# A change to a kernel

A Trainium2 kernel in Tile for eight cores. Each change is traced through the code before it is run; then its result is given, and at the end why.

## The inputs

From the reference program:

~~~python
D_MODEL = 2048
BATCH = 1
SEQ = 256
DEPTH = 1
PLE_DIM = 256
HGRN_HEADS = 8
HGRN_HEAD_DIM = 128
HGRN_WIDTH = HGRN_HEADS * HGRN_HEAD_DIM
HGRN_CHUNK = 64
MOBA_HEADS = 8
MOBA_HEAD_DIM = 128
MOBA_WIDTH = MOBA_HEADS * MOBA_HEAD_DIM
MOBA_BLOCK = 256
MOBA_TOPK = 3
MOBA_QBLOCK = 64
ROPE_THETA = 10000.0
N_GROUPS = 4
EXPERTS_PER_GROUP = 8
N_EXPERTS = N_GROUPS * EXPERTS_PER_GROUP
TOPK_IN_GROUP = 2
D_EXPERT = 512
MOE_ROW_BLOCK = 128
IN_COLS = 4 * HGRN_WIDTH + 3 * MOBA_WIDTH + 2 * D_MODEL
EPS = 1e-6
NEG_INF = -1e30
kernel_name = "hybrid_hgrn2_moba_hmoe_block"
_drawn_inputs = setup_float32
def setup_float32(seed: int = 0) -> dict:
    key = jax.random.key(0)
    ks = jax.random.split(key, 20)
    f32 = jnp.float32
    nrm = lambda k, shape, s: jax.random.normal(k, shape, f32) * s
    gain = lambda k, shape: 1.0 + 0.02 * jax.random.normal(k, shape, f32)
    return {
        "x": nrm(ks[0], (BATCH, SEQ, D_MODEL), 1.0),
        "p": nrm(ks[1], (DEPTH, BATCH, SEQ, PLE_DIM), 1.0),
        "norm_mix_g": gain(ks[2], (DEPTH, D_MODEL)),
        "w_in": nrm(ks[3], (DEPTH, D_MODEL, IN_COLS), D_MODEL ** -0.5),
        "hgrn_lb_raw": nrm(ks[4], (DEPTH + 1, HGRN_WIDTH), 0.5),
        "hgrn_norm_g": gain(ks[5], (DEPTH, HGRN_HEAD_DIM)),
        "w_up_hgrn": nrm(ks[6], (DEPTH, HGRN_WIDTH, D_MODEL), HGRN_WIDTH ** -0.5),
        "w_up_moba": nrm(ks[7], (DEPTH, MOBA_WIDTH, D_MODEL), MOBA_WIDTH ** -0.5),
        "w_out": nrm(ks[8], (DEPTH, D_MODEL, D_MODEL), D_MODEL ** -0.5),
        "norm_ffn_g": gain(ks[9], (DEPTH, D_MODEL)),
        "w_router_group": nrm(ks[10], (DEPTH, D_MODEL, N_GROUPS), D_MODEL ** -0.5),
        "w_router_expert": nrm(ks[11], (DEPTH, D_MODEL, N_EXPERTS), D_MODEL ** -0.5),
        "w_exp_gate": nrm(ks[12], (DEPTH, N_EXPERTS, D_MODEL, D_EXPERT), D_MODEL ** -0.5),
        "w_exp_up": nrm(ks[13], (DEPTH, N_EXPERTS, D_MODEL, D_EXPERT), D_MODEL ** -0.5),
        "w_exp_down": nrm(ks[14], (DEPTH, N_EXPERTS, D_EXPERT, D_MODEL), D_EXPERT ** -0.5),
        "norm_ple_g": gain(ks[15], (DEPTH, D_MODEL)),
        "w_ple_gate": nrm(ks[16], (DEPTH, D_MODEL, D_MODEL), D_MODEL ** -0.5),
        "w_ple_proj": nrm(ks[17], (DEPTH, PLE_DIM, D_MODEL), PLE_DIM ** -0.5),
        "norm_final_g": gain(ks[18], (D_MODEL,)),
    }
def setup_float32(seed=0):
    import zlib
    import numpy as np
    out = dict(_drawn_inputs(seed))
    spreads = {}
    factors = {'hgrn_norm_g': 3.319, 'norm_ple_g': 49.601, 'norm_final_g': 8.09, 'norm_ffn_g': 2.817}
    for name, (base, spread) in spreads.items():
        noise = np.random.default_rng([zlib.crc32(name.encode()), seed]).standard_normal(out[name].shape)
        drawn = base * np.exp(spread * noise) if base else spread * noise
        out[name] = __import__('jax').numpy.asarray(drawn.astype(out[name].dtype))
    for name, factor in factors.items():
        out[name] = (out[name] * factor).astype(out[name].dtype)
    return out
def setup_inputs():
    return {k: jnp.asarray(v).astype(jnp.bfloat16) for k, v in setup_float32(0).items()}
~~~

## The kernel

This version passes the check below. Parts that the changes do not touch are left out, as marked.

~~~python
import numpy as np
from contextlib import ExitStack
import concourse.bass as bass
import concourse.tile as tile
from concourse import mybir
from concourse.libnrt import PhysicalAddress, get_dma_mask_from_physical, logical_to_physical_core_id
BF = mybir.dt.bfloat16
H16 = mybir.dt.float16
F32 = mybir.dt.float32
U8 = mybir.dt.uint8
I8 = mybir.dt.int8
I32 = mybir.dt.int32
A = mybir.ActivationFunctionType
O = mybir.AluOpType
AX = mybir.AxisListType
ET = mybir.EngineType
ALL8 = ("core_a", "core_b", "hbm")
GROUPS = [list(range(8))]
EPS = 1e-6
RK = 2.5247633
RS = RK * RK / 256.0
D = 2048
STEP = 32
NLE = "natural_log_exp_and_others"
EXPSET = "exp_and_others"
def input_shard_spec():
    return {
        "hgrn_lb_raw": (None, ALL8),
        "w_up_hgrn": (None, None, ALL8),
        "w_up_moba": (None, None, ALL8),
        "w_out": (None, None, ALL8),
        "norm_ffn_g": (None, ALL8),
        "w_router_group": (None, ALL8, None),
        "w_router_expert": (None, ALL8, None),
        "w_exp_gate": (None, ALL8, None, None),
        "w_exp_up": (None, ALL8, None, None),
        "w_exp_down": (None, ALL8, None, None),
        "norm_ple_g": (None, ALL8),
        "w_ple_gate": (None, None, ALL8),
        "w_ple_proj": (None, None, ALL8),
        "norm_final_g": (ALL8,),
    }
def _trig():
    inv = (10000.0 ** (-np.arange(64, dtype=np.float32) / np.float32(64))).astype(np.float32)
    ang = inv.astype(np.float64)[:, None] * np.concatenate([16.0 * np.arange(16), np.arange(16)])[None, :]
    return np.concatenate([np.cos(ang), np.sin(ang)], 1).astype(np.float32)
def kernel(tc, ins, outs):
    nc = tc.nc
    trig_d = nc.inline_tensor(_trig(), name="cst_trig")
    pid = nc.partition_id()
    V, S, G, T, SP = nc.vector, nc.scalar, nc.gpsimd, nc.tensor, nc.sync
    w_in = ins["w_in"][0]
    with ExitStack() as ctx:
        ctx.enter_context(nc.allow_non_contiguous_dma("small parameter loads"))
# ... lines 55 to 57 left out
        def ps(shape, dt=F32):
            return pp.tile(shape, dt, name="ps", tag="ps")
        def sb(name, shape, dt=F32, tag=None, bufs=None):
            if tag is None:
                return mp.tile(shape, dt, name=name)
            return mp.tile(shape, dt, name=name, tag=tag, bufs=bufs or 1)
        def tmp(name, shape=(128, 256), dt=F32):
            return mp.tile(list(shape), dt, name=name, tag="t1", bufs=8)
        def big(name, tag, dt, pat, **kw):
            n = 4160 if dt in (BF, H16) else 2080
            t = mp.tile([128, n], dt, name=name, tag=tag)
            return t[:, 0:n - n // 65].rearrange(pat, **kw)
        dmas = []
        def wload(srcs, shape, sub=None, into=None, grain=512):
            t = wp.tile([128] + shape, BF, name="w", tag="w") if into is None else into
            dsts = [t[:]] if sub is None else sub(t)
            for d_, s_ in zip(dsts, srcs):
                n_ = d_.shape[1]
                m_ = max(1, n_ * d_.shape[2] // grain)
                for h_ in range(m_):
                    r_ = slice(h_ * n_ // m_, (h_ + 1) * n_ // m_)
                    i_ = SP.dma_start(out=d_[:, r_], in_=s_[:, r_])
                    ahead = (7 if grain == 512 else 4)
                    if len(dmas) >= ahead:
                        tc.add_manual_dep(
# ... lines 83 to 86 left out
                    dmas.append(i_)
            return t
        def allgather(stream, send, recv, pat="R p f -> S p R f", behind=None):
            with tc.collective(replica_groups=GROUPS, shared_outs=[recv], sems=1, stream=stream) as cc:
                (r,) = cc.sems
                inc = cc.remote_dma_broadcast_einops(recv, send, remote_sem=r, repeat=pat)
                if behind is not None:
                    tc.add_manual_dep(cc.last_trigger.ins, behind.ins.name,
                                      mybir.DependencyInfo(mybir.DependencyClass.NoSync, mybir.DependencyReason.SCHED_ONLY),
                                      reason="the smaller exchange first")
                cc.wait_inc(r, inc, acquire=[recv])
            return cc.last_trigger
        def alltoall(stream, send, recv):
            with tc.collective(replica_groups=GROUPS, shared_outs=[recv], sems=1, stream=stream) as cc:
                (r_,) = cc.sems
                inc = cc.remote_dma_broadcast_einops(recv, send, remote_sem=r_, rearrange="R p S f -> S p R f")
                cc.wait_inc(r_, inc, acquire=[recv])
        def to_rank0(stream, pairs):
            with tc.collective(replica_groups=GROUPS, shared_outs=[recv for _, recv in pairs], sems=len(pairs), stream=stream) as cc:
                for arm in tc.SwitchCoreId([ET.Pool], n=256):
                    rank = arm.logical % 8
                    to = logical_to_physical_core_id(arm.logical - rank, arm.node_id_4, trn_type="TRN2")
                    pa, mask = PhysicalAddress.from_phys(to), get_dma_mask_from_physical(arm.pa.phys, to)
                    for (send, recv), sem in zip(pairs, cc.sems):
                        cc.remote_dma(recv[:, rank, :], send, remote_sem=sem, pid=pa.pnc, routing_id=pa.rid, dma_engine_mask=mask)
                        if rank == 0:
                            n = 0
                            for k in range(8):
                                src = logical_to_physical_core_id(arm.logical + k, arm.node_id_4, trn_type="TRN2")
                                n += bin(get_dma_mask_from_physical(src, to)).count("1")
                            cc.wait_inc(sem, n, acquire=[recv])
        def swap(stream, send, recv):
            with tc.collective(replica_groups=GROUPS, shared_outs=[recv], sems=1, stream=stream) as cc:
                (r,) = cc.sems
                for arm in tc.SwitchCoreId([ET.Pool], n=256):
                    rank = arm.logical % 8
                    to = logical_to_physical_core_id(arm.logical - rank + (rank ^ 1), arm.node_id_4, trn_type="TRN2")
                    pa, mask = PhysicalAddress.from_phys(to), get_dma_mask_from_physical(arm.pa.phys, to)
                    cc.remote_dma(recv, send, remote_sem=r, pid=pa.pnc, routing_id=pa.rid, dma_engine_mask=mask)
                    back = get_dma_mask_from_physical(to, arm.pa.phys)
                    cc.wait_inc(r, bin(back).count("1"), acquire=[recv])
        def halves(ap, j):
            return ap.rearrange("p (c j) -> p j c", j=2)[:, j, :]
        def kp(ap):
            return ap.rearrange("(k p) c -> p k c", p=128)
        ctx.enter_context(tc.manual_schedule(engines={ET.PE, ET.Activation, ET.DVE, ET.SP}))
        x_sb = big("x_sb", "B0", BF, "p (a d) -> p a d", a=2)
# ... lines 134 to 137 left out
        S.dma_start(out=rows[0:16, :], in_=ins["norm_mix_g"][0].rearrange("(k p) -> k p", p=128))
        S.dma_start(out=rows[17:19, :], in_=ins["hgrn_lb_raw"][:, :])
        S.dma_start(out=rows[16:17, :], in_=ins["hgrn_norm_g"][:, :])
        turn = sb("turn", [64, 64])
        S.dma_start(out=turn[:], in_=trig_d[:, :])
        diff = sb("diff", [128, 128], I32, tag="t1", bufs=8)
        G.iota(diff[:], pattern=[[1, 128]], base=0, channel_multiplier=-1)
        identb_, trib_, rotb_ = (sb(nm, [128, 128], BF) for nm in ("identb", "trib", "rotb"))
        V.tensor_scalar(out=identb_[:], in0=diff[:], scalar1=0.0, scalar2=None, op0=O.is_equal)
        V.tensor_scalar(out=trib_[:], in0=diff[:], scalar1=0.0, scalar2=None, op0=O.is_gt)
        identb, trib, rotb = identb_[:], trib_[:], rotb_[:]
        srow, tcol = (sb(nm, [128, 128], I32, tag="t1", bufs=8) for nm in ("srow", "tcol"))
        G.iota(srow[:], pattern=[[0, 128]], base=0, channel_multiplier=1)
        G.iota(tcol[:], pattern=[[1, 128]], base=0, channel_multiplier=0)
        iota_ = sb("iota_", [128, 32], BF)
        V.tensor_copy(out=iota_[:], in_=tcol[:, 0:32])
        iotab = iota_[:]
        slot_i32 = sb("slot_i32", [128, 1], I32)
        V.tensor_scalar(out=slot_i32[:], in0=srow[:, 0:1], scalar1=31, scalar2=None, op0=O.bitwise_and)
        slot_i = sb("slot_i", [128, 1])
        V.tensor_copy(out=slot_i[:], in_=slot_i32[:])
        xbits = sb("xbits", [128, 128], I32, tag="t1", bufs=8)
        V.tensor_tensor(out=xbits[:], in0=srow[:], in1=tcol[:], op=O.bitwise_xor)
        xf = sb("xf", [128, 128], tag="t1", bufs=8)
        V.tensor_mul(out=xf[:], in0=xbits[:], in1=trib)
        V.tensor_scalar(out=xbits[:], in0=xf[:].bitcast(I32), scalar1=23, scalar2=None, op0=O.logical_shift_right)
        cstm = sb("cstm", [128, 8, 128], U8)
        V.tensor_copy(out=cstm[:, 0, :], in_=identb)
# ... lines 166 to 168 left out
        V.tensor_scalar(out=neg[:], in0=diff[:], scalar1=-64.0, scalar2=None, op0=O.is_equal)
        V.scalar_tensor_tensor(out=rotb, in0=diff[:], scalar=64.0, in1=neg[:], op0=O.is_equal, op1=O.subtract)
        own_, oth_, pair_ = pid % 2, (pid + 1) % 2, (pid // 2) * 256
        def pair_cols(base):
            return [wload([kp(w_in[kk * 1024:(kk + 1) * 1024, bass.ds(pair_ + base, 256)])], [8, 256], grain=1024) for kk in range(2)]
        w_fq = pair_cols(oth_ * 1024)
        w_vg = pair_cols(own_ * 1024 + 2048)
# ... lines 176 to 193 left out
        G.tensor_copy(out=identf[:], in_=identb)
        identh = sb("identh", [128, 128], H16)
        G.tensor_copy(out=identh[:], in_=identb)
        ehot_ = sb("ehot", [128, 4], BF)
        G.affine_select(out=ehot_[:], in_=onesb[:, 0:4], pattern=[[-32, 4]], compare_op=O.is_ge, fill=0.0, base=0, channel_multiplier=1)
        G.affine_select(out=ehot_[:], in_=ehot_[:], pattern=[[32, 4]], compare_op=O.is_ge, fill=0.0, base=31, channel_multiplier=-1)
        ehot = ehot_[:]
        twice = sb("twice", [64, 2, 64], H16)
        G.tensor_copy(out=twice[:], in_=identb[0:64, 0:64].unsqueeze(1).to_broadcast([64, 2, 64]))
        causal = sb("causal", [128, 128])
        G.tensor_scalar(out=causal[:], in0=trib, scalar1=-1e30, scalar2=None, op0=O.mult)
# ... lines 205 to 208 left out
        ca, cb, sa, sb_ = (turn[:, 16 * i:16 * i + 16] for i in range(4))
        for i, (terms, op) in enumerate(((((ca, cb), (sa, sb_)), O.subtract), (((sa, cb), (ca, sb_)), O.add))):
            for part, (u_, v_) in zip(parts_, terms):
                G.tensor_tensor(out=part[:].rearrange("p (a b) -> p a b", a=16), in0=u_.unsqueeze(2).to_broadcast([64, 16, 16]),
                                in1=v_.unsqueeze(1).to_broadcast([64, 16, 16]), op=O.mult)
            G.tensor_tensor(out=trigf[:, 256 * i:256 * i + 256], in0=parts_[0][:], in1=parts_[1][:], op=op)
        S.preload_act_table_set(NLE)
        ss0 = sb("ss0", [128, 2])
        jk = [sb("jk%d" % a, [128, D], BF, tag="B%d" % (4 + a)) for a in range(2)]
        S.activation(out=jk[0][:], in_=x_sb[:, 0, :], func=A.Square, accum_out=ss0[:, 0:1])
# ... lines 219 to 221 left out
        V.tensor_copy(out=par[:], in_=pr[:])
        g_mix, g_hn, lbr = par[:, 0:16], par[:, 16:17], par[:, 17:19]
        V.scalar_tensor_tensor(out=jk[1][:], in0=x_sb[:, 1, :], scalar=1.0, in1=x_sb[:, 1, :], op0=O.mult, op1=O.mult,
                               accum_out=ss0[:, 1:2])
# ... lines 226 to 238 left out
        V.tensor_sub(out=th[:], in0=lbr[:, 0:1], in1=lbr[:, 1:2])
        V.tensor_scalar(out=th[:], in0=th[:], scalar1=-80.0, scalar2=None, op0=O.max)
        for k4 in range(4):
            for k in range(4):
                kt = k4 * 4 + k
                S.activation(out=xh[:, kt, :], in_=pts[k4][:, k, :], func=A.Copy, scale=g_mix[:, kt:kt + 1])
            if k4 == 0:
                S.activation(out=rs[:], in_=ss0[:], func=A.Ln, scale=1.0 / D, bias=epsb[:, 0:1])
                S.activation(out=rs[:], in_=rs[:], func=A.Exp, scale=-0.5)
                S.activation(out=th[:], in_=th[:], func=A.Exp, scale=-1.0)
            for k in range(4):
                kt = k4 * 4 + k
                V.scalar_tensor_tensor(out=xl[:, kt, :], in0=pts[k4][:, k, :], scalar=g_mix[:, kt:kt + 1],
                                       in1=xh[:, kt, :], op0=O.mult, op1=O.subtract)
            if k4 == 0:
                for a in range(2):
                    V.tensor_scalar(out=dg[:, a, :], in0=identf[:], scalar1=rs[:, a:a + 1], scalar2=None, op0=O.mult)
        rows2 = sb("rows2", [2, 128], BF)
        S.dma_start(out=rows2[0:2, :], in_=ins["norm_ple_g"][0].rearrange("(k p) -> k p", p=128))
        gffn_b = sb("gffn_b", [128, 256], BF)
        grow = sb("grow", [1, 512], BF)
        S.dma_start(out=grow[:, 0:256], in_=ins["norm_ffn_g"][:, :])
        S.dma_start(out=grow[:, 256:512], in_=ins["norm_final_g"][:].rearrange("(a d) -> a d", a=1))
        S.dma_start(out=wr_b[:, 0:8], in_=ins["w_router_group"][0].rearrange("(p j) e -> p (j e)", j=2))
        S.dma_start(out=wr_b[:, 8:72], in_=ins["w_router_expert"][0].rearrange("(p j) e -> p (j e)", j=2))
        xo = sb("xo", [128, 2, 256], BF)
        G.tensor_copy(out=xo[:], in_=x_sb[:, :, bass.ds(pid * 256, 256)])
        S.preload_act_table_set(EXPSET)
        lb = sb("lb", [128, 1])
        V.tensor_scalar(out=lb[:], in0=th[:], scalar1=1.0, scalar2=None, op0=O.add)
        V.reciprocal(out=lb[:], in_=lb[:])
        hA = sb("hA", [128, 1])
        V.tensor_scalar(out=hA[:], in0=lb[:], scalar1=-0.5, scalar2=0.5, op0=O.mult, op1=O.add)
        hB = sb("hB", [128, 1])
        V.tensor_scalar(out=hB[:], in0=lb[:], scalar1=0.5, scalar2=0.5, op0=O.mult, op1=O.add)
        gn = sb("gn", [128, 1])
        V.tensor_scalar(out=gn[:], in0=g_hn, scalar1=0.5, scalar2=None, op0=O.mult)
        def projT(w, two, mid=None):
            p_ = ps([128, 256])
            for kt in range(16):
                T.matmul(p_[:], lhsT=w(kt), rhs=xh[:, kt, :], start=kt == 0, stop=kt == 15 and not two)
                if two:
                    T.matmul(p_[:], lhsT=w(kt), rhs=xl[:, kt, :], start=False, stop=kt == 15)
                if mid is not None:
                    mid(kt)
            return p_
        def pair_proj(w, two, blocks=(0, 1), p_=None, mid=None):
            p_ = ps([128, 512]) if p_ is None else p_
            for kt in range(16):
                for b in blocks:
                    w_ = w[kt // 8][:, kt % 8, b * 128:(b + 1) * 128]
                    o_, first, last = p_[:, b * 256:(b + 1) * 256], kt == 0 and b == blocks[0], kt == 15 and b == blocks[-1]
                    T.matmul(o_, lhsT=w_, rhs=xh[:, kt, :], start=first, stop=last and not two)
                    if two:
                        T.matmul(o_, lhsT=w_, rhs=xl[:, kt, :], start=False, stop=last)
                if kt == 7 and mid is not None:
                    mid()
            return p_
# ... lines 297 to 300 left out
        V.tensor_copy(out=rsB[:], in_=prb[:])
        cosR = sb("cosR", [128, 256], tag="cosR")
        sinR = sb("sinR", [128, 256])
        def flat(t):
            return t[:].rearrange("p k t -> p (k t)")
        def mine(t):
            return flat(t)[:, bass.ds(own_ * 256, 256)]
        def theirs(t):
            return flat(t)[:, bass.ds(oth_ * 256, 256)]
        def share(stream, p_, both, recv):
            z = tmp("z_" + stream)
            V.tensor_mul(out=z[:], in0=p_[:, bass.ds(oth_ * 256, 256)], in1=rsB[:])
            swap(stream, z[:], recv[:])
            V.tensor_mul(out=mine(both), in0=p_[:, bass.ds(own_ * 256, 256)], in1=rsB[:])
# ... lines 315 to 317 left out
        def gate_z(p_, name):
            z = tmp(name)
            V.tensor_mul(out=z[:], in0=p_[:], in1=rsB[:])
            return z
        def tanh_half(z, name, out=None):
            t_ = tmp(name) if out is None else out
            S.activation(out=t_[:] if out is None else out, in_=z, func=A.Tanh, scale=0.5)
            return t_
        t_fq = sb("t_fq", [128, 2, 256], tag="x1")
        S.activation(out=mine(t_fq), in_=mine(z_fq), func=A.Tanh, scale=0.5)
        S.activation(out=theirs(t_fq), in_=r_fq[:], func=A.Tanh, scale=0.5)
        V.tensor_copy(out=theirs(z_fq), in_=r_fq[:])
        zq = z_fq[:, 1, :]
        fg = tmp("fg")
        V.tensor_scalar(out=fg[:], in0=t_fq[:, 0, :], scalar1=hA[:, 0:1], scalar2=hB[:, 0:1], op0=O.mult, op1=O.add)
        V.tensor_scalar(out=fg[:], in0=fg[:], scalar1=1e-19, scalar2=None, op0=O.max)
        kk_ = sb("kk", [128, 256], tag="kk")
        V.tensor_scalar(out=kk_[:], in0=fg[:], scalar1=-1.0, scalar2=1.0, op0=O.mult, op1=O.add)
        kk16 = sb("kk16", [128, 256], H16, tag="kk16")
        G.tensor_copy(out=kk16[:], in_=kk_[:])
        q2 = sb("q2", [128, 256], tag="q2")
        V.scalar_tensor_tensor(out=q2[:], in0=t_fq[:, 1, :], scalar=1.0, in1=zq, op0=O.add, op1=O.mult)
        q16 = sb("q16", [128, 256], H16)
        G.tensor_copy(out=q16[:], in_=q2[:])
        S.preload_act_table_set(NLE)
        lf = tmp("lf")
        S.activation(out=lf[:], in_=fg[:], func=A.Ln)
        bb = sb("bb", [128, 256], tag="bb")
        V.tensor_tensor_scan(out=bb[:], data0=onesf[:], data1=lf[:], initial=0.0, op0=O.mult, op1=O.add)
# ... lines 347 to 368 left out
        def level(l):
            p_s = ps([128, 2, 128])
            for i in range(2):
                sl = slice(i * 128, (i + 1) * 128)
                if l < 0:
                    T.matmul(p_s[:, i, :], lhsT=kk16[:, sl], rhs=q16[:, sl], start=True, stop=True)
                else:
                    T.matmul(p_s[:, i, :], lhsT=kd[:, l, sl], rhs=qd[:, l, sl], start=True, stop=True)
            V.copy_predicated(out=acc[:], mask=cstm[:, l + 1:l + 2, :].to_broadcast([128, 2, 128]), data=p_s[:])
        def gate_proj(nm, j, two, mid=None):
            return projT(lambda kt: w_g[nm, kt // 8][:, kt % 8, j * 128:(j + 1) * 128], two, mid)
        V.tensor_mul(out=cosR[:], in0=p_tr[:, 0:256], in1=rsB[:])
        V.tensor_mul(out=sinR[:], in0=p_tr[:, 256:512], in1=rsB[:])
# ... lines 382 to 390 left out
        V.tensor_scalar(out=g_ple[:], in0=pr2[:], scalar1=1.0 / 32.0, scalar2=None, op0=O.mult)
# ... lines 392 to 395 left out
        V.tensor_scalar(out=g_ffn[:], in0=pr3[:], scalar1=0.5, scalar2=None, op0=O.mult)
# ... lines 397 to 401 left out
        V.tensor_copy(out=wrs[:, :, 0:36], in_=wr[:])
        V.tensor_sub(out=wrs[:, :, 36:72], in0=wr[:], in1=wrs[:, :, 0:36])
# ... lines 404 to 406 left out
        def fold_T(g):
            pt = ps([128, 2, 2, 128], BF)
            for i in range(2):
                for j in range(2):
                    T.transpose(pt[:, i, j, :], halves(w_o[g // 4][:, 2 * (g % 4) + i, :], j), identb)
            wTs[g] = mp.tile([128, 2, 2, 128], BF, name="wT", tag="t1", bufs=8)
            S.activation(out=wTs[g][:], in_=pt[:], func=A.Copy)
        def fold(g):
            if g % 4 == 0:
                wTs["p"] = ps([128, 4, 2, 36])
            pw = wTs["p"]
            for i in range(2):
                for j in range(2):
                    for h in range(2):
                        T.matmul(pw[:, g % 4, i, :], lhsT=wTs[g][:, i, j, :], rhs=wrs[:, j, h * 36:(h + 1) * 36],
                                 start=g % 4 == 0 and i + j + h == 0, stop=g % 4 == 3 and i + j + h == 3)
            if g % 4 == 3:
                S.activation(out=sndW[:, g - 3:g + 1], in_=pw[:], func=A.Copy)
        def x_logits():
            pt = ps([128, 2, 256], BF)
            for j in range(2):
                for a in range(2):
                    T.transpose(pt[:, j, a * 128:(a + 1) * 128], halves(xo[:, a, :], j), identb)
            xoT = mp.tile([128, 2, 256], BF, name="xoT", tag="t1", bufs=8)
            S.activation(out=xoT[:], in_=pt[:], func=A.Copy, scale=2.0)
            pl = ps([36, 256])
            for j in range(2):
                for h in range(2):
                    T.matmul(pl[:], lhsT=wrs[:, j, h * 36:(h + 1) * 36], rhs=xoT[:, j, :], start=j + h == 0, stop=j + h == 2)
            S.activation(out=lgx[:], in_=pl[:], func=A.Copy)
# ... lines 437 to 457 left out
        def rope(who, out):
            ra, rb = tmp("ra"), tmp("rb")
            V.tensor_mul(out=ra[:], in0=p_kq[:, bass.ds(who * 256, 256)], in1=cosR[:])
            V.tensor_mul(out=rb[:], in0=p_r[:, bass.ds(who * 256, 256)], in1=sinR[:])
            V.tensor_add(out=out, in0=ra[:], in1=rb[:])
# ... lines 463 to 469 left out
        V.tensor_copy(out=theirs(z_vg), in_=r_vg[:])
        V.tensor_mul(out=gt["b"][:, 0, :], in0=p_gb0[:], in1=rsB[:])
        p_vh = ps([128, 2, 128])
        vh = sb("vhh", [128, 2, 128], tag="kk")
        def between(kt):
            if kt % 2 == 0 and kt < 12:
                fold_T(2 + kt // 2)
                fold(kt // 2)
            if kt == 5:
                for a in range(2):
                    T.transpose(p_vh[:, a, :], z_vg[:, 0, a * 128:(a + 1) * 128], identf[:])
                S.activation(out=vh[:], in_=p_vh[:], func=A.Copy)
# ... lines 482 to 487 left out
        V.tensor_scalar(out=og3[:], in0=zog, scalar1=-80.0, scalar2=None, op0=O.max)
        S.activation(out=og3[:], in_=og3[:], func=A.Exp, scale=-1.0)
        S.activation(out=og3[:], in_=og3[:], func=A.Ln, bias=onesf[:, 0:1])
        S.activation(out=og3[:], in_=og3[:], func=A.Exp, scale=-1.0)
# ... lines 492 to 496 left out
        V.scalar_tensor_tensor(out=og3[:], in0=og3[:], scalar=gn[:, 0:1], in1=zog, op0=O.mult, op1=O.mult)
        sc01 = sb("sc01", [128, 128])
        S.activation(out=sc01[:], in_=p_s7[:], func=A.Copy)
        rope(own_, mine(kq))
        V.tensor_copy(out=theirs(kq), in_=r_kq[:])
# ... lines 502 to 506 left out
        S.activation(out=osq[:], in_=p_o[:], func=A.Square)
        V.tensor_mul(out=gt["b"][:, 1, :], in0=p_gb1[:], in1=rsB[:])
# ... lines 509 to 511 left out
        S.activation(out=rso[:], in_=p_m[:], func=A.Ln, scale=0.25 / 128.0, bias=epsb[:, 0:1])
        S.activation(out=rso[:], in_=rso[:], func=A.Exp, scale=-0.5)
        S.preload_act_table_set(EXPSET)
        V.tensor_mul(out=rso[:], in0=rso[:], in1=og3[:])
        oh = tmp("oh")
        V.tensor_mul(out=oh[:], in0=p_o[:], in1=rso[:])
        sndH = sb("sndH8", [128, 1024], U8, tag="sndH")[:, 0:772]
        evH = mp.tile([128, 8320], U8, name="evH", tag="B3")[:, 0:8192].rearrange("p (r f) -> p r f", r=8)[:, :, 0:772]
        def parts(t):
            return t[..., 0:512].bitcast(H16), t[..., 512:768].bitcast(I8), t[..., 768:772].bitcast(F32)
        s_hi, s_lo, s_sc = parts(sndH)
        top = sb("top", [128, 1])
        V.tensor_copy(out=s_hi, in_=oh[:])
        V.tensor_reduce(out=top[:], in_=oh[:], axis=AX.X, op=O.max, apply_absolute_value=True)
        V.tensor_scalar(out=s_sc, in0=top[:], scalar1=1e-30, scalar2=2.0 ** -11 / 127.0, op0=O.max, op1=O.mult)
        V.reciprocal(out=top[:], in_=s_sc)
        rest = tmp("rest")
        V.tensor_sub(out=rest[:], in0=oh[:], in1=s_hi)
        V.tensor_scalar(out=s_lo, in0=rest[:], scalar1=top[:, 0:1], scalar2=None, op0=O.mult)
# ... lines 531 to 533 left out
        scale = 128.0 ** -0.5
        V.tensor_add(out=vm[:], in0=omv[:], in1=r_mv[:])
        P_ = [sb("P0", [128, 128], H16), sb("P1", [128, 256], H16)]
# ... lines 537 to 557 left out
        S.activation(out=gt["b"][:], in_=gt["b"][:], func=A.Tanh, scale=0.5)
# ... lines 559 to 564 left out
        PT = sb("PT", [128, 3, 128], H16)
        V.tensor_copy(out=PT[:], in_=p_t[:])
# ... lines 567 to 572 left out
        V.tensor_copy(out=sndA[:], in_=p_om[:])
# ... lines 574 to 580 left out
        def up_h(j):
            p_ = ps([128, 256])
            for i in range(2):
                for r in range(8):
                    T.matmul(p_[:], lhsT=w_uh[:, r, j * 128:(j + 1) * 128], rhs=low[:, r, :] if i else parts(evH[:, r, :])[0],
                             start=r == 0 and i == 0, stop=r == 7 and i == 1)
            return p_
        def gated(nm, j, p_):
            m_ = tmp("m" + nm)
            V.scalar_tensor_tensor(out=m_[:], in0=gt[nm][:, j, :], scalar=1.0, in1=p_[:], op0=O.add, op1=O.mult)
            return m_
        def up_m(j):
            p_ = ps([128, 256])
            for r in range(8):
                T.matmul(p_[:], lhsT=w_um[:, r, j * 128:(j + 1) * 128], rhs=evA[:, r, :], start=r == 0, stop=r == 7)
            return p_
# ... lines 597 to 599 left out
        def merge(j, ma, p_):
            m_ = gated("b", j, p_)
            V.tensor_add(out=sndM[j], in0=m_[:], in1=ma[:])
            evM.append(b0[:, 0] if j == 0 else big("evM1", "B1", H16, "p (r f) -> p r f", r=8)[:, :, 0:256])
            allgather("e2%d" % j, sndM[j], evM[j])
            V.tensor_add(out=m_[:], in0=m_[:], in1=ma[:])
            return m_
        def logits(j, m_):
            T.matmul(p_l[:], lhsT=wW[:, j * 36:(j + 1) * 36], rhs=m_[:], start=j == 0, stop=j == 1)
# ... lines 609 to 628 left out
        def x1_mm(j, a):
            for r in range(8):
                kt = 2 * r + j
                T.matmul(p_x[a][:], lhsT=evM[j][:, r, a * 128:(a + 1) * 128], rhs=w_o[kt // 8][:, kt % 8, :],
                         start=j == 0 and r == 0, stop=j == 1 and r == 7)
# ... lines 634 to 644 left out
        for a in range(2):
            V.scalar_tensor_tensor(out=x1[:, a, :], in0=p_x[a][:], scalar=0.5, in1=xo[:, a, :], op0=O.mult, op1=O.add)
            S.activation(out=jk2[:], in_=x1[:, a, :], func=A.Square, accum_out=ss1[:, a:a + 1])
        V.tensor_mul(out=x1g[:].rearrange("p (a c) -> p a c", a=2), in0=x1[:], in1=gffn_b[:].unsqueeze(1).to_broadcast([128, 2, 256]))
# ... lines 649 to 654 left out
        gmx = sb("gmx", [128, 2, 1])
        V.reduce_max(out=gmx[:], in_=lg[:, :, 0:4], axis=AX.X)
        goh = sb("goh", [128, 2, 4])
        V.tensor_tensor(out=goh[:], in0=lg[:, :, 0:4], in1=gmx[:].to_broadcast([128, 2, 4]), op=O.is_equal)
        V.tensor_scalar(out=goh[:], in0=goh[:], scalar1=1e30, scalar2=-1e30, op0=O.mult, op1=O.add)
        em = sb("em", [128, 2, 32])
        for a in range(2):
            V.tensor_tensor(out=em[:, a, :].rearrange("p (g e) -> p g e", g=4),
                            in0=lg[:, a, 4:36].rearrange("p (g e) -> p g e", g=4),
                            in1=goh[:, a, :].unsqueeze(2).to_broadcast([128, 4, 8]), op=O.add)
        m8 = sb("m8", [128, 2, 8])
        for a in range(2):
# ... lines 667 to 673 left out
        sel = sb("sel", [128, 2, 32])
        V.tensor_scalar(out=sel[:], in0=selb[:], scalar1=-512.0, scalar2=512.0, op0=O.mult, op1=O.add)
        pos = sb("pos", [128, 2, 32], BF)
        V.tensor_add(out=pos[:], in0=sel[:], in1=p_c[:])
# ... lines 678 to 680 left out
        def choose(chosen, pos_):
            for h in range(2):
                for a in range(2):
                    es = slice(16 * h, 16 * h + 16)
                    V.tensor_tensor(out=chosen[:, a, :].rearrange("p (e s) -> p e s", e=32)[:, es, :],
                                    in0=iotab.unsqueeze(1).to_broadcast([128, 16, 32]),
                                    in1=pos_[:, a, es].unsqueeze(2).to_broadcast([128, 16, 32]), op=O.is_equal)
# ... lines 688 to 706 left out
        most = sb("most", [128, 1])
        V.reduce_max(out=most[:], in_=p_n[:], axis=AX.X)
        most_i = sb("most_i", [128, 1], I32)
        V.tensor_copy(out=most_i[:], in_=most[:])
        S.preload_act_table_set(NLE)
        u1 = sb("u1", [128, 2, 1])
        V.tensor_reduce(out=u1[:], in_=evS1[:].rearrange("p r f -> p f r"), axis=AX.X, op=O.add)
        rs2 = sb("rs2", [128, 2, 1])
        S.activation(out=rs2[:], in_=u1[:], func=A.Ln, scale=1.0 / D, bias=epsb[:, 0:1])
        S.activation(out=rs2[:], in_=rs2[:], func=A.Exp, scale=-0.5)
        gd = sb("gd", [128, 2, 4])
        V.tensor_sub(out=gd[:], in0=lg[:, :, 0:4], in1=gmx[:].to_broadcast([128, 2, 4]))
# ... lines 719 to 721 left out
        for a in range(2):
            S.activation(out=ge[:, a, :], in_=gd[:, a, :], func=A.Exp, accum_out=gsum[:, a, :])
        own = sb("own", [128, 2, 5])
        V.tensor_copy(out=own[:, :, 0:4], in_=em[:, :, bass.ds(pid * 4, 4)])
# ... lines 726 to 728 left out
        eo = sb("eo", [128, 2, 5])
        S.activation(out=eo[:], in_=own[:], func=A.Exp)
        S.preload_act_table_set(EXPSET)
        den = sb("den", [128, 2, 1])
        V.scalar_tensor_tensor(out=den[:], in0=eo[:, :, 4:5], scalar=1.0, in1=gsum[:], op0=O.add, op1=O.mult)
        V.reciprocal(out=den[:], in_=den[:])
        inf5 = sb("inf5", [128, 2, 5])
# ... lines 736 to 739 left out
        ev6 = mp.tile([128, 2, 8, 256], BF, name="ev6", tag="B3")
        G.memset(ev6[:], 1.0)
        evF = [sb("evF%d" % a, [128, 8, 2]) for a in range(2)]
        for a in range(2):
            G.memset(evF[a][:], 1.0)
        spare = {25: sb("wxB5", [128, 4, 512], BF, tag="B5")}
        for i, tag in enumerate(("B2", "B1", "B0")):
# ... lines 747 to 774 left out
        def slot_scales(p_):
# ... lines 776 to 780 left out
            ws = sb("ws", [128, 1], tag="ws")
            V.reduce_sum(out=ws[:], in_=wtmp[:], axis=AX.X)
            hrs = sb("hrs", [128, 1], tag="hrs")
            V.tensor_scalar(out=hrs[:], in0=rs_s, scalar1=0.5, scalar2=None, op0=O.mult)
            wsr = sb("wsr", [128, 1], tag="wsr")
            V.tensor_scalar(out=wsr[:], in0=ws[:], scalar1=rs_s, scalar2=hrs[:, 0:1], op0=O.mult, op1=O.mult)
            return hrs, wsr
        def glu(p_gate, p_up, scales, tg, actT):
            hrs, wsr = scales
            S.activation(out=tg, in_=p_gate[:], func=A.Tanh, scale=hrs[:, 0:1])
            V.scalar_tensor_tensor(out=tg, in0=tg, scalar=1.0, in1=p_gate[:], op0=O.add, op1=O.mult)
            act = sb("act", [128, 512], BF, tag="kk")
            V.scalar_tensor_tensor(out=act[:], in0=p_up[:], scalar=wsr[:, 0:1], in1=tg, op0=O.mult, op1=O.mult)
            p_at = ps([128, 4, 128], BF)
            for k in range(4):
                T.transpose(p_at[:, k, :], act[:, k * 128:(k + 1) * 128], identb)
            V.tensor_copy(out=actT[:], in_=p_at[:])
# ... lines 798 to 804 left out
        def slots_T(pos_, dst):
            p_pt2 = ps([32, 256], BF)
            for a in range(2):
                T.transpose(p_pt2[:, a * 128:(a + 1) * 128], pos_[:, a, :], identb)
            posT = sb("posT", [32, 256], BF, tag="posT")
            V.tensor_copy(out=posT[:], in_=p_pt2[:])
            for r in range(8):
                p_r = ps([128, 256])
                T.matmul(p_r[:], lhsT=expand[:, 4 * r:4 * r + 4, :].rearrange("k e s -> k (e s)"), rhs=posT[:], start=True, stop=True)
                V.tensor_scalar(out=dst[:, r, :], in0=p_r[:], scalar1=slot_i[:, 0:1], scalar2=None, op0=O.is_equal)
        slots_T(pos, selT)
        most_r = nc.values_load(most_i[0:1, 0:1], engines=[ET.PE, ET.Activation, ET.DVE, ET.Pool], min_val=0, max_val=256)
        def further(rd):
            with tc.If(most_r > STEP * rd):
                pos_ = sb("pos_", [128, 2, 32], BF, tag="pos_")
                V.tensor_scalar(out=pos_[:], in0=pos[:], scalar1=-float(STEP) * rd, scalar2=None, op0=O.add)
                g2 = big("g2", "B1", BF, "p (h q) -> p h q", h=2)
                chosen = g2[:, 0, :].rearrange("p (a s) -> p a s", a=2)
# ... lines 823 to 832 left out
                def load(src):
                    w = mp.tile([128, 512], BF, name="w1", tag="t1", bufs=8)
                    G.dma_start(out=w[:], in_=src)
                    return w
                pg, pu = ps([128, 512]), ps([128, 512])
                for kt in range(16):
# ... lines 839 to 870 left out
        for n in range(4):
# ... lines 872 to 874 left out
            for e in range(4):
                src = wd_d[e, :, n * 512:(n + 1) * 512].rearrange("(k p) d -> p k d", p=128)
                if n < 3:
                    wd[e] = wload([src], [4, 512])
                else:
                    wd[e] = wp.tile([128, 4, 512], BF, name="w", tag="w")
            if n == 3:
                for e, k in order:
                    wload([wd_d[e, k * 128:(k + 1) * 128, n * 512:(n + 1) * 512].unsqueeze(1)], None,
                          into=wd[e], sub=lambda t: [t[:, k:k + 1, :]])
            for e, k in order:
                for i in range(2):
                    T.matmul(p_y[i][32 * e:32 * e + 32, :], lhsT=actT[:, k, 32 * e:32 * e + 32],
                             rhs=wd[e][:, k, i * 256:(i + 1) * 256], start=k == 0, stop=k == 3, tile_position=(0, 32 * e))
            V.tensor_copy(out=sndY[:, :, 2 * n, :], in_=p_y[0][:].rearrange("p (j c) -> p j c", j=2))
            for j in range(2):
                y_last = S.activation(out=sndY[:, j, 2 * n + 1, :], in_=p_y[1][:, j * 128:(j + 1) * 128], func=A.Copy)
        p_sb = sb("p_sb", [128, 2, 256], BF, tag="sndH")
        dmas.append(SP.dma_start(out=p_sb[:], in_=ins["p"][0, 0].rearrange("(a p) d -> p a d", p=128)))
        w_pp = wload([kp(ins["w_ple_proj"][0])], [2, 256])
        w_pg = [wp.tile([128, 8, 256], BF, name="w", tag="w") for _ in range(2)]
        def load_pg(lo, hi, behind):
            i_ = SP.dma_start(out=w_pg[lo // 8][:, lo % 8:lo % 8 + hi - lo, :], in_=kp(ins["w_ple_gate"][0, lo * 128:hi * 128, :]))
            tc.add_manual_dep(i_.ins, behind.ins.name,
                              mybir.DependencyInfo(mybir.DependencyClass.Sync, mybir.DependencyReason.DATA),
                              reason="behind the exchange")
            dmas.append(i_)
        for lo, hi in ((0, 2), (2, 4), (4, 7)):
            load_pg(lo, hi, dmas[-6])
        for lo, hi in ((7, 8), (8, 10), (10, 12), (12, 15)):
            load_pg(lo, hi, y_last)
        for j in range(2):
            alltoall("e4%d" % j, sndY[:, j], evY[:, j])
        def rsqrt_fast(name, u):
            yi, w, s_ = sb(name + "y", [128, 1], I32), sb(name + "w", [128, 1]), sb(name + "s", [128, 1])
            y = yi[:].bitcast(F32)
            def guess():
                V.tensor_scalar(out=yi[:], in0=u[:].bitcast(I32), scalar1=-0.5, scalar2=1597319615.0, op0=O.mult, op1=O.add)
            def square():
                V.scalar_tensor_tensor(out=w[:], in0=y, scalar=u[:, 0:1], in1=y, op0=O.mult, op1=O.mult)
            def inner():
                V.scalar_tensor_tensor(out=s_[:], in0=w[:], scalar=3.26384856, in1=w[:], op0=O.subtract, op1=O.mult)
            def outer():
                V.scalar_tensor_tensor(out=y, in0=s_[:], scalar=4.78856524, in1=y, op0=O.add, op1=O.mult)
            return y, [guess, square, inner, outer]
        def keep_busy(n):
            p_w = ps([128, 256])
            for _ in range(n):
                T.matmul(p_w[:], lhsT=identb, rhs=selT[:, 0, :], start=True, stop=True)
        keep_busy(4)
        p_pt = ps([128, 2, 256], BF)
        for a in range(2):
            for k in range(2):
                T.transpose(p_pt[:, k, a * 128:(a + 1) * 128], p_sb[:, a, k * 128:(k + 1) * 128], identb)
        pT = sb("pT", [128, 2, 256], BF, tag="bb")
        S.activation(out=pT[:], in_=p_pt[:], func=A.Copy)
        keep_busy(5)
        p_pp = ps([128, 2, 256])
        for a in range(2):
            for k in range(2):
                T.matmul(p_pp[:, a, :], lhsT=pT[:, k, a * 128:(a + 1) * 128], rhs=w_pp[:, k, :], start=k == 0, stop=k == 1)
        hpp = sb("hpp", [128, 2, 256], H16, tag="Ta")
        S.activation(out=hpp[:], in_=p_pp[:], func=A.Copy, scale=0.5)
        x2T = sb("x2T", [128, 2, 2, 128], tag="Tb")
        sq = sb("sq", [128, 2, 2, 128], BF, tag="sndM0")
        sndP = sb("sndP", [128, 2, 2, 128], BF, tag="sndM1")
        ss2 = [sb("ss2%d" % a, [128, 1]) for a in range(2)]
        evS = [sb("evS%d" % a, [128, 8]) for a in range(2)]
        hx = sb("hx", [128, 2, 256], H16, tag="x1")
        p_x2 = []
        def combine(a, between=None):
            ta = slice(a * 128, (a + 1) * 128)
            for j in range(2):
                p_ = ps([128, 128])
                for r in range(8):
                    T.matmul(p_[:], lhsT=evY[:, j, r, :], rhs=selT[:, r, ta], start=r == 0, stop=r == 7)
                if j == 1 and between is not None:
                    between()
                made = V.scalar_tensor_tensor(out=sndP[:, a, j, :], in0=p_[:], scalar=g_ple[:, j:j + 1], in1=x1Tg[:, j, ta],
                                              op0=O.mult, op1=O.add)
                if a == 1 and j == 0:
                    load_pg(15, 16, made)
                pieces.append((a, j))
                V.tensor_add(out=x2T[:, a, j, :], in0=p_[:], in1=x1T[:, j, ta])
                S.activation(out=sq[:, a, j, :], in_=x2T[:, a, j, :], func=A.Square)
        def send_pieces():
            for a, j in pieces:
                allgather("e5%d%d" % (a, j), sndP[:, a, j, :], evP[:, a, j], behind=sums_sent[0] if a == 1 else None)
            pieces.clear()
        pieces, sums_sent = [], []
        def tokens_first(a, js=(0, 1)):
            for j in js:
                if j == 0:
                    p_x2.append(ps([128, 2, 128]))
                T.transpose(p_x2[a][:, j, :], x2T[:, a, j, :], identf[:])
        def sums(a):
            p_ss = ps([128, 1])
            for j in range(2):
                T.matmul(p_ss[:], lhsT=sq[:, a, j, :], rhs=onesb[:, 0:1], start=j == 0, stop=j == 1)
            V.tensor_scalar(out=ss2[a][:], in0=p_ss[:], scalar1=RS / D, scalar2=RS * EPS / 8.0, op0=O.mult, op1=O.add)
            sums_sent.append(allgather("e5s%d" % a, ss2[a][:], evS[a][:].unsqueeze(2)))
        combine(0)
        send_pieces()
        combine(1, lambda: sums(0))
        send_pieces()
        p_zz = [ps([128, 256]) for _ in range(2)]
        def gate_z2(a, jrs):
            for j, r in jrs:
                kt = 2 * r + j
                T.matmul(p_zz[a][:], lhsT=evP[:, a, j, r, :], rhs=w_pg[kt // 8][:, kt % 8, :],
                         start=j == 0 and r == 0, stop=j == 1 and r == 7)
        def residual(a, lo=0, hi=256):
            V.tensor_add(out=hx[:, a, lo:hi], in0=p_x2[a][:].rearrange("p j c -> p (j c)")[:, lo:hi], in1=hpp[:, a, lo:hi])
        u2 = [sb("u2%d" % a, [128, 1]) for a in range(2)]
        hr, steps = zip(*[rsqrt_fast("hr%d" % a, u2[a]) for a in range(2)])
        x3 = sb("x3", [128, 2, 256], H16, tag="kr")
        snd6 = [sb("snd6%d" % a, [128, 256], BF, tag=("skq", "kk16")[a]) for a in range(2)]
        sndF = [sb("sndF%d" % a, [128, 2]) for a in range(2)]
        for a in range(2):
            G.memset(sndF[a][:], RS * EPS / 8.0)
        l16 = sb("l16", [128, 1])
        G.memset(l16[:], float(np.log(RK)))
        tz = [tmp("tz", dt=H16) for _ in range(2)]
        def rms(a):
            V.tensor_reduce(out=u2[a][:], in_=evS[a][:], axis=AX.X, op=O.add)
        def finish(a, other, turns):
            turns = iter(turns)
            def some():
                for _ in range(next(turns)):
                    next(other)()
            S.activation(out=tz[a][:], in_=p_zz[a][:], func=A.Tanh, scale=hr[a])
            some()
            V.tensor_mul(out=tz[a][:], in0=tz[a][:], in1=hpp[:, a, :])
            some()
            V.tensor_add(out=x3[:, a, :], in0=tz[a][:], in1=hx[:, a, :])
            some()
            S.activation(out=jk2[:], in_=x3[:, a, :], func=A.Square, scale=(RS / D) ** 0.5, accum_out=sndF[a][:, 0:1])
            V.tensor_mul(out=snd6[a][:], in0=x3[:, a, :], in1=gfin_b[:])
            some()
        tokens_first(0)
        tokens_first(1, (0,))
        residual(0)
        gate_z2(0, [(0, r) for r in range(7)])
        rms(0)
        steps[0][0]()
        sums(1)
        for step in steps[0][1:]:
            step()
        residual(1, 0, 128)
        gate_z2(0, [(1, r) for r in range(7)] + [(0, 7), (1, 7)])
        rms(1)
        finish(0, iter(steps[1]), (1, 1, 1, 1))
        to_rank0("e60", [(sndF[0][:], evF[0][:]), (snd6[0][:], ev6[:, 0])])
        uf0 = sb("uf0", [128, 1])
        rf0, steps = rsqrt_fast("rf", uf0)
        gate_z2(1, [(j, r) for j in range(2) for r in range(8)])
        tokens_first(1, (1,))
        residual(1, 128, 256)
        finish(1, iter([lambda: V.tensor_reduce(out=uf0[:], in_=evF[0][:], axis=AX.XY, op=O.add)] + steps), (0, 0, 1, 4))
        to_rank0("e61", [(sndF[1][:], evF[1][:]), (snd6[1][:], ev6[:, 1])])
        S.preload_act_table_set(NLE)
        od = outs[0][0].rearrange("(a p) d -> p a d", p=128)
        ot = [sb("ot%d" % a, [128, D], BF, tag="B%d" % (4 + a)) for a in range(2)]
        d3 = [ev6[:, a] for a in range(2)]
        o3 = [ot[a][:].rearrange("p (r c) -> p r c", r=8) for a in range(2)]
        def scaled(a, lo, hi, rf, n):
            if n < 256:
                S.activation(out=o3[a][:, lo:hi, n:256], in_=d3[a][:, lo:hi, n:256], func=A.Copy, scale=rf)
            V.tensor_scalar(out=o3[a][:, lo:hi, 0:n], in0=d3[a][:, lo:hi, 0:n], scalar1=rf, scalar2=None, op0=O.mult)
            SP.dma_start(out=od[:, a, lo * 256:hi * 256], in_=ot[a][:, lo * 256:hi * 256])
        scaled(0, 0, 2, rf0, 256)
        scaled(0, 2, 5, rf0, 256)
        scaled(0, 5, 8, rf0, 256)
        uj = sb("uj", [128, 8, 2])
        uf1 = sb("uf1", [128, 1])
        rf1 = sb("rf1", [128, 1])
        S.activation(out=uj[:], in_=evF[1][:], func=A.Copy, accum_out=uf1[:])
        S.activation(out=rf1[:], in_=uf1[:], func=A.Ln)
        S.activation(out=rf1[:], in_=rf1[:], func=A.Exp, scale=-0.5, bias=l16[:, 0:1])
        scaled(1, 0, 2, rf1[:, 0:1], 192)
        scaled(1, 2, 5, rf1[:, 0:1], 160)
        scaled(1, 5, 8, rf1[:, 0:1], 160)
~~~

## The check

Each version is built for the chip and then run in the instruction-level simulator with its race detector on. The run must end, and the outputs must be finite and agree with the reference within bounds. A version can fail by a data race, a semaphore race, a deadlock, NaN or inf, wrong values, a read of memory that it has not written, or a refusal by the build. The simulator fills memory that was never written with NaN and refuses most reads of bytes that still belong to an earlier tile. Tile gives a tile its slot at its first write; tiles of one tag take their slots in the order in which the code first writes them, while other ready work may be reordered; a deadlock over slots is found when the kernel is built.

## Change 1, to the kernel above

~~~diff
--- before.py
+++ after.py
@@ -905,18 +905,11 @@
             load_pg(lo, hi, y_last)
         for j in range(2):
             alltoall("e4%d" % j, sndY[:, j], evY[:, j])
-        def rsqrt_fast(name, u):
-            yi, w, s_ = sb(name + "y", [128, 1], I32), sb(name + "w", [128, 1]), sb(name + "s", [128, 1])
-            y = yi[:].bitcast(F32)
-            def guess():
-                V.tensor_scalar(out=yi[:], in0=u[:].bitcast(I32), scalar1=-0.5, scalar2=1597319615.0, op0=O.mult, op1=O.add)
-            def square():
-                V.scalar_tensor_tensor(out=w[:], in0=y, scalar=u[:, 0:1], in1=y, op0=O.mult, op1=O.mult)
-            def inner():
-                V.scalar_tensor_tensor(out=s_[:], in0=w[:], scalar=3.26384856, in1=w[:], op0=O.subtract, op1=O.mult)
-            def outer():
-                V.scalar_tensor_tensor(out=y, in0=s_[:], scalar=4.78856524, in1=y, op0=O.add, op1=O.mult)
-            return y, [guess, square, inner, outer]
+        def root(name, u):
+            y = sb(name + "y", [128, 1])
+            def power():
+                G.tensor_scalar(out=y[:], in0=u[:], scalar1=RK ** -2, scalar2=-0.5, op0=O.mult, op1=O.pow)
+            return y[:, 0:1], power
         def keep_busy(n):
             p_w = ps([128, 256])
             for _ in range(n):
@@ -986,7 +979,7 @@
         def residual(a, lo=0, hi=256):
             V.tensor_add(out=hx[:, a, lo:hi], in0=p_x2[a][:].rearrange("p j c -> p (j c)")[:, lo:hi], in1=hpp[:, a, lo:hi])
         u2 = [sb("u2%d" % a, [128, 1]) for a in range(2)]
-        hr, steps = zip(*[rsqrt_fast("hr%d" % a, u2[a]) for a in range(2)])
+        hr, power = zip(*[root("hr%d" % a, u2[a]) for a in range(2)])
         x3 = sb("x3", [128, 2, 256], H16, tag="kr")
         snd6 = [sb("snd6%d" % a, [128, 256], BF, tag=("skq", "kk16")[a]) for a in range(2)]
         sndF = [sb("sndF%d" % a, [128, 2]) for a in range(2)]
@@ -997,42 +990,34 @@
         tz = [tmp("tz", dt=H16) for _ in range(2)]
         def rms(a):
             V.tensor_reduce(out=u2[a][:], in_=evS[a][:], axis=AX.X, op=O.add)
-        def finish(a, other, turns):
-            turns = iter(turns)
-            def some():
-                for _ in range(next(turns)):
-                    next(other)()
+        def finish(a, other=None):
             S.activation(out=tz[a][:], in_=p_zz[a][:], func=A.Tanh, scale=hr[a])
-            some()
             V.tensor_mul(out=tz[a][:], in0=tz[a][:], in1=hpp[:, a, :])
-            some()
             V.tensor_add(out=x3[:, a, :], in0=tz[a][:], in1=hx[:, a, :])
-            some()
+            if other is not None:
+                other()
             S.activation(out=jk2[:], in_=x3[:, a, :], func=A.Square, scale=(RS / D) ** 0.5, accum_out=sndF[a][:, 0:1])
             V.tensor_mul(out=snd6[a][:], in0=x3[:, a, :], in1=gfin_b[:])
-            some()
         tokens_first(0)
         tokens_first(1, (0,))
         residual(0)
         gate_z2(0, [(0, r) for r in range(7)])
         rms(0)
-        steps[0][0]()
+        power[0]()
         sums(1)
-        for step in steps[0][1:]:
-            step()
         residual(1, 0, 128)
         gate_z2(0, [(1, r) for r in range(7)] + [(0, 7), (1, 7)])
         rms(1)
-        finish(0, iter(steps[1]), (1, 1, 1, 1))
+        power[1]()
+        finish(0)
         to_rank0("e60", [(sndF[0][:], evF[0][:]), (snd6[0][:], ev6[:, 0])])
         uf0 = sb("uf0", [128, 1])
-        rf0, steps = rsqrt_fast("rf", uf0)
+        rf0, power = root("rf", uf0)
         gate_z2(1, [(j, r) for j in range(2) for r in range(8)])
         tokens_first(1, (1,))
         residual(1, 128, 256)
-        finish(1, iter([lambda: V.tensor_reduce(out=uf0[:], in_=evF[0][:], axis=AX.XY, op=O.add)] + steps), (0, 0, 1, 4))
+        finish(1, lambda: (V.tensor_reduce(out=uf0[:], in_=evF[0][:], axis=AX.XY, op=O.add), power()))
         to_rank0("e61", [(sndF[1][:], evF[1][:]), (snd6[1][:], ev6[:, 1])])
-        S.preload_act_table_set(NLE)
         od = outs[0][0].rearrange("(a p) d -> p a d", p=128)
         ot = [sb("ot%d" % a, [128, D], BF, tag="B%d" % (4 + a)) for a in range(2)]
         d3 = [ev6[:, a] for a in range(2)]
@@ -1047,10 +1032,9 @@
         scaled(0, 5, 8, rf0, 256)
         uj = sb("uj", [128, 8, 2])
         uf1 = sb("uf1", [128, 1])
-        rf1 = sb("rf1", [128, 1])
+        rf1, power = root("rf1", uf1)
         S.activation(out=uj[:], in_=evF[1][:], func=A.Copy, accum_out=uf1[:])
-        S.activation(out=rf1[:], in_=uf1[:], func=A.Ln)
-        S.activation(out=rf1[:], in_=rf1[:], func=A.Exp, scale=-0.5, bias=l16[:, 0:1])
-        scaled(1, 0, 2, rf1[:, 0:1], 192)
-        scaled(1, 2, 5, rf1[:, 0:1], 160)
-        scaled(1, 5, 8, rf1[:, 0:1], 160)
+        power()
+        scaled(1, 0, 2, rf1, 192)
+        scaled(1, 2, 5, rf1, 160)
+        scaled(1, 5, 8, rf1, 160)
~~~

### Trace

1. The diff, hunk by hunk.
 - Hunk 1: `rsqrt_fast` (tiles `yi`, `w`, `s_`, four DVE steps) becomes `root`: one [128,1] F32 tile `name + "y"` and one `G.tensor_scalar` with `mult` then `pow`.
 - Hunk 2: `hr, power` are unpacked from `root("hr0", u2[0])` and `root("hr1", u2[1])`.
 - Hunk 3: `finish` loses `turns`. `power[0]()` and `power[1]()` follow their `rms`. `rf0, power = root("rf", uf0)`. The lambda passed to `finish(1, ...)` reduces `evF[0]` and calls `power()`. The last `S.preload_act_table_set(NLE)` goes.
 - Hunk 4: `rf1` becomes `root("rf1", uf1)`. The Ln and Exp go, and `scaled(1, ...)` takes `rf1` directly.
 - No PSUM bank and no explicit semaphore is altered.

2. Arithmetic of `root` against the removed steps. Old: with y near u^-0.5, w = u·y² = 1, `inner` gives (1 − 3.26384856)·1 = −2.26384856, and `outer` multiplies y by 4.78856524 − 2.26384856 = 2.52471668. That is close to RK = 2.5247633. New: (u·RK^-2)^-0.5 = RK·u^-0.5, without the polynomial error. In the consumer, u2 = RS·(mean + EPS) with RS = RK²/256, so hr = 16/sqrt(mean + EPS). `g_ple` carries 1/32, so the Tanh argument is half the normalised gate, as a sigmoid through tanh needs. The values agree.

3. Old `rf1`: exp(−0.5·ln(u) + ln(RK)) = RK·u^-0.5. New: the same expression through `pow`. `scaled(1, ...)` receives the same scale, so no factor is lost.

4. Is the base of the power ever zero, negative or unwritten? `u2[a]` is reduced from eight `evS[a]` entries, each holding a sum of squares times RS/D plus RS·EPS/8, so it is positive. `uf0` and `uf1` add `evF` entries: the second column of each pair is `RS * EPS / 8.0` from the memset of `sndF`, and the first is a sum of squares. On cores other than rank 0, `G.memset(evF[a][:], 1.0)` leaves sixteen ones, so the sum is 16 and the result is RK/4. No NaN or inf follows.

5. Is the operand set legal on GpSimd? `u` is `u2`, `uf0` or `uf1`, all made by `sb`, which allocates from `mp`, and `y` is too. Those tiles are DVE and ACT operands of SBUF kind elsewhere; none comes from `ps`. The Trainium skill says GpSimd cannot touch PSUM, and this instruction touches none. Both scalars are immediates and the dtypes are F32 throughout. Whether `O.pow` is accepted on this engine is something the Trainium skill does not say. The printed lines show `G.tensor_scalar` only with `O.mult`. This remains the open risk for a refusal.

6. First-write tracing for each new name. `hr0y`: written by `power[0]()` after `rms(0)`, first read by `S.activation(out=tz[0][:] ... scale=hr[a])` in `finish(0)`. `hr1y`: written by `power[1]()` before `finish(0)`, first read in `finish(1)`. `rfy`: written in the lambda, called inside `finish(1)`, first read in `scaled(0, 0, 2, rf0, 256)`. `rf1y`: written by `power()` after the `uj` Copy with `accum_out=uf1[:]`, first read in `scaled(1, 0, 2, rf1, 192)`. Every write is traced before its read, so a dependency is recorded between Pool and the reading engine.

7. Python binding: does `power` refer to the right function? First it is a tuple, indexed with 0 and 1. Then `rf0, power = root("rf", uf0)` rebinds it; the lambda runs inside `finish(1, ...)`, before `rf1, power = root("rf1", uf1)`. So the lambda calls the `rf` version and the last `power()` the `rf1` version. `steps` is no longer named in any changed line. `finish(0)` uses the default `other=None`. `hr[a]` is a [128,1] AP, as before, and `scaled` receives an AP where it formerly received `rf1[:, 0:1]`.

8. Does moving work to Pool form a wait cycle with the exchanges? Pool is not in `manual_schedule(engines={ET.PE, ET.Activation, ET.DVE, ET.SP})`, so it may be reordered, and the `to_rank0` and `swap` arms run on Pool. In program order: e5s0, the a=1 pieces, power[0], e5s1, power[1], e60, power rf, e61, power rf1.
 - power[0] needs DVE `rms(0)`, which needs `evS[0]` from e5s0, sent earlier. e5s1 needs `ss2[1]` from DVE and PE, neither of which waits on power[0] up to there.
 - power[1] needs e5s1. e60 needs `finish(0)`, which needs power[0] but not power[1]. If Pool takes e60 before power[1], rank 0 waits for the other cores' sends, and none of those needs power[1].

9. Same question for e61 on rank 0. DVE in `finish(1)`: mul, add, the reduce of `evF[0]`, then the `snd6[1]` mul. The reduce waits for e60 from all cores. Those sends precede `finish(1)` on every core. The power of `rf` follows the reduce, and nothing in e61 reads `rfy`. If Pool put `rf` after the e61 wait, `scaled(0, ...)` would be late, and no send of any core follows it. The final power needs `evF[1]` through ACT, after e61. No cycle appears in either order.

10. Removed order on DVE: the old steps for `hr[1]` were interleaved through `finish(0)` and carried no wait for any other engine. Their removal takes away no ordering that `tz`, `x3` or `snd6` relied on, since those have their own data dependencies. The `tz` mul of `finish(1)` reads tanh, which waits on `hr1y`.

11. Is a Pool write racing with a later Pool read? The Trainium skill warns that consecutive Pool instructions are no barrier between Q7 cores. Each `pow` reads and writes the same partitions it serves, and its input comes from DVE or ACT, with a cross-engine dependency. `sndF` memsets are consumed by sends through tracked dependencies, untouched.

12. Activation tables. After the removed NLE preload the ACT work is Copy in `scaled` and the `uj` Copy; the Trainium skill says copy is in every set. Before it, Tanh and Square run under EXPSET, loaded earlier. Ln and Exp have no remaining use after that point, so no function is missing. `l16` is written by `G.memset` and no longer read, which leaves a dead tile and no hazard.

13. Space: per `root` one 4-byte-per-partition tile replaces three, and `rf1` is exchanged for `rf1y`. Growth is negative, and no name collides: `hr0y`, `hr1y`, `rfy`, `rf1y`.

14. Weighing. No fault was found on any schedule. The riskiest new access is the Pool `pow` on `u2`, closed for order by `rms(a)` preceding `power[a]()` and for memory by `sb`. What stays uncertain is acceptance of `pow` on GpSimd, which would be a refusal by the build. The forecast is a pass.

Verdict before the run: it passes the check (chance of passing: 85 in 100).

### Result

The version was refused by the build.

~~~text
AssertionError: tensor_scalar on nc.gpsimd: op0=mult and op1=pow must each be one of bypass, add, subtract, mult, max, min, is_equal, is_gt, is_ge, is_le, is_lt, the Pool engine's TENSOR_SCALAR op set (neuron-cc: NCC_IXCG966 "Instruction engine check failed (Pool)"; a bit-vector op pair is a Vector-engine-only form there, NCC_IBIR766). not_equal and the bit-vector ops run on nc.vector.tensor_scalar; divide, pow, mod and abs_max on neither engine's tensor_scalar
~~~

## Trying a fix

The message rejects `G.tensor_scalar` in `power()`: its pair is `op0=mult`, `op1=pow`, and `pow` is outside Pool's list. Step 5 left this open. All four roots, `hr0`, `hr1`, `rf` and `rf1`, go through that line, which change 1 added. Vector's `tensor_scalar` refuses `pow` too, so swapping the engine prefix cures nothing. With `RS` unchanged, the repair must supply RK·u^-0.5 from accepted operations. The removed bit guess is valid on Vector; its correction, w² − 3.26384856w + 4.78856524 with w = u·y², equals (w − 1.63192428)² + 2.12538839, which takes only `mult`, `subtract` and `add` on Pool. Mending `root` serves every caller and leaves the last Ln, Exp and NLE preload removed.

~~~diff
--- before.py
+++ after.py
@@ -907,8 +907,15 @@
             alltoall("e4%d" % j, sndY[:, j], evY[:, j])
         def root(name, u):
-            y = sb(name + "y", [128, 1])
+            yi, w = sb(name + "y", [128, 1], I32), sb(name + "w", [128, 1])
+            y = yi[:].bitcast(F32)
             def power():
-                G.tensor_scalar(out=y[:], in0=u[:], scalar1=RK ** -2, scalar2=-0.5, op0=O.mult, op1=O.pow)
-            return y[:, 0:1], power
+                V.tensor_scalar(out=yi[:], in0=u[:].bitcast(I32), scalar1=-0.5, scalar2=1597319615.0, op0=O.mult, op1=O.add)
+                G.tensor_tensor(out=w[:], in0=y, in1=y, op=O.mult)
+                G.tensor_tensor(out=w[:], in0=w[:], in1=u[:], op=O.mult)
+                G.tensor_scalar(out=w[:], in0=w[:], scalar1=1.63192428, scalar2=None, op0=O.subtract)
+                G.tensor_tensor(out=w[:], in0=w[:], in1=w[:], op=O.mult)
+                G.tensor_scalar(out=w[:], in0=w[:], scalar1=2.12538839, scalar2=None, op0=O.add)
+                G.tensor_tensor(out=y, in0=y, in1=w[:], op=O.mult)
+            return y, power
         def keep_busy(n):
             p_w = ps([128, 256])
~~~

No `pow` remains, and the Pool operations are `mult`, `subtract` and `add` on SBUF tiles. At w = 1 the factor is 0.39932830 + 2.12538839 = 2.52471669, as before. Four roots need eight [128, 1] tiles where the original needed ten. The new risks are six dependent Pool instructions per root beside the exchanges and a later fault hidden by the refusal; each waits only on earlier sends, so a pass is likely. Chance of passing: 84 in 100.

The patched version passed the check.

The run confirms that the patched `root` builds and that its values pass the check; the patched version was not run on a chip. The patch cures the fault, as no `pow` is left. It gives up the single-instruction root: the bit guess returns to DVE, six Pool instructions follow it, and `rf1` now carries the approximation too. The polynomial itself had already run in its nested form in the first kernel; its completed square, split over Pool instructions, was run only here, for all four roots at once.

## Why change 1 failed

The deciding rule comes from the message: both ops of a `tensor_scalar` must belong to the engine's set for that instruction, and one legal op does not admit the other. Operands, order and slots play no part. Before the change, three roots used accepted op pairs on DVE in `rsqrt_fast`, and `rf1` took Ln and Exp on ScalarE.

On a chip. The build refuses this version, so no program exists and nothing reaches a chip.

The trace in hindsight. Step 5 named the risk without settling it, and step 14 went wrong. Step 5 noted that the printed `G.tensor_scalar` uses only `O.mult`, and step 14 still forecast a pass. Dtype, memory and immediates were checked; the op pair was left open and then outweighed.

The printed code gave a warning but no proof: the printed lines of the passing kernel never use `pow`, and they spend four DVE steps in `rsqrt_fast`, or Ln and Exp, to obtain an inverse root. An op absent from all the printed lines, on an engine with its own op set, deserved more doubt than a chance of 85 allowed.

Step 8 is wrong that rank 0 waits if Pool takes e60 before `power[1]`, and step 9 supposes a Pool wait at e61 in the same way. By default `cc.wait_inc` only declares that the semaphore will gain a count; it executes nothing and holds no engine, and this core's later reads and writes of the acquired `evF` and `ev6` tiles wait. Their conclusion that there is no cycle stands. Step 13 stands for change 1. The algebra of steps 2 and 3 stands, but the patched version returns to the polynomial, whose values the run accepts.

To carry over. When a change puts an ALU op into an instruction of an engine where the kernel has not used it, check that op against that engine's set for that exact instruction; for GpSimd `tensor_scalar` the message's list excludes `pow`, while `mult`, `subtract` and `add` are in it.
